# A change to a kernel

A Trainium2 kernel in Tile. Each change is traced through the code before it is run; then its result is given, and at the end why.

## The inputs

From the reference program:

~~~python
D_MODEL = 1024
BATCH = 1
SEQ = 256
DEPTH = 2
CHUNK = 64
N_META = 16
D_CONV = 512
CONV_WIDTH = 31
N_HEADS = 8
Q_LORA = 256
KV_LORA = 128
NOPE_DIM = 64
ROPE_DIM = 32
QK_DIM = NOPE_DIM + ROPE_DIM
V_DIM = 64
ROPE_THETA = 10000.0
Q_BLOCK = 128
N_IN = 2 * D_CONV + Q_LORA + KV_LORA + ROPE_DIM + 2 * D_MODEL
PEER_HEADS = 8
PEER_QDIM = 256
PEER_HALF = PEER_QDIM // 2
N_KEYS = 128
N_EXPERTS = N_KEYS * N_KEYS
PEER_TOPK = 16
PEER_BLOCK = 256
EPS = 1e-6
MASK_VALUE = -1e30
PAD_CHUNK = 2 ** 30
kernel_name = 'hybrid_conv_mla_peer_trunk'
_drawn_inputs = setup_inputs
def setup_inputs(seed: int = 0) -> dict:
    key = jax.random.key(seed)
    ks = jax.random.split(key, 24)
    f32 = jnp.float32
    def w(k, shape, fan_in):
        return jax.random.normal(k, shape, f32) * (fan_in ** -0.5)
    def gain(k, shape):
        return 1.0 + 0.02 * jax.random.normal(k, shape, f32)
    def bias(k, shape):
        return 0.02 * jax.random.normal(k, shape, f32)
    return {
        'x': jax.random.normal(ks[0], (BATCH, SEQ, D_MODEL), f32),
        'meta_tokens': jax.random.normal(ks[1], (N_META, D_MODEL), f32),
        'mix_norm_g': gain(ks[2], (DEPTH, D_MODEL)),
        'w_in': w(ks[3], (DEPTH, D_MODEL, N_IN), D_MODEL),
        'conv_w': w(ks[4], (DEPTH, CONV_WIDTH, D_CONV), CONV_WIDTH),
        'conv_b': bias(ks[5], (DEPTH, D_CONV)),
        'conv_ln_g': gain(ks[6], (DEPTH, D_CONV)),
        'conv_ln_b': bias(ks[7], (DEPTH, D_CONV)),
        'w_conv_out': w(ks[8], (DEPTH, D_CONV, D_MODEL), D_CONV),
        'q_a_norm_g': gain(ks[9], (DEPTH, Q_LORA)),
        'w_uq': w(ks[10], (DEPTH, Q_LORA, N_HEADS * QK_DIM), Q_LORA),
        'kv_a_norm_g': gain(ks[11], (DEPTH, KV_LORA)),
        'w_ukv': w(ks[12], (DEPTH, KV_LORA, N_HEADS * (NOPE_DIM + V_DIM)), KV_LORA),
        'q_norm_g': gain(ks[13], (DEPTH, QK_DIM)),
        'k_norm_g': gain(ks[14], (DEPTH, QK_DIM)),
        'w_mla_out': w(ks[15], (DEPTH, N_HEADS * V_DIM, D_MODEL), N_HEADS * V_DIM),
        'w_out': w(ks[16], (DEPTH, D_MODEL, D_MODEL), D_MODEL),
        'ffn_norm_g': gain(ks[17], (DEPTH, D_MODEL)),
        'peer_wq': w(ks[18], (DEPTH, D_MODEL, PEER_HEADS * PEER_QDIM), D_MODEL),
        'peer_keys': w(ks[19], (DEPTH, PEER_HEADS, 2, N_KEYS, PEER_HALF), PEER_HALF),
        'peer_u': w(ks[20], (DEPTH, N_EXPERTS, D_MODEL), D_MODEL),
        'peer_v': w(ks[21], (DEPTH, N_EXPERTS, D_MODEL), D_MODEL),
    }
def setup_inputs(seed=0):
    import zlib
    import numpy as np
    out = dict(_drawn_inputs(seed))
    spreads = {}
    factors = {'mix_norm_g': 5.042,
     'conv_b': 3.018,
     'conv_ln_g': 5.179,
     'conv_ln_b': 6.083,
     'q_a_norm_g': 8.0,
     'kv_a_norm_g': 8.0,
     'q_norm_g': 8.0,
     'k_norm_g': 8.0,
     'ffn_norm_g': 8.0,
     'peer_wq': 2.835,
     'peer_keys': 2.827,
     'peer_u': 3.112,
     'peer_v': 2.811}
    for name, (base, spread) in spreads.items():
        noise = np.random.default_rng([zlib.crc32(name.encode()), seed]).standard_normal(out[name].shape)
        drawn = base * np.exp(spread * noise) if base else spread * noise
        out[name] = jnp.asarray(drawn.astype(out[name].dtype))
    for name, factor in factors.items():
        out[name] = (out[name] * factor).astype(out[name].dtype)
    return out
~~~

## The kernel

This version passes the check below. Parts that the changes do not touch are left out, as marked.

~~~python
from contextlib import ExitStack
import concourse.bass as bass
import concourse.tile as tile
from concourse import mybir
from concourse._compat import with_exitstack
F32 = mybir.dt.float32
F32R = mybir.dt.float32r
F16 = mybir.dt.float16
I32 = mybir.dt.int32
U32 = mybir.dt.uint32
AF = mybir.ActivationFunctionType
OP = mybir.AluOpType
AX = mybir.AxisListType
PSUM = bass.MemoryType.PSUM
D = 1024
NL = 2
META = 16
T = 272
NH = 8
KW = 31
EPS = 1e-6
NEG = -3.0e38
WS = 16384.0
TAPS = [6, 6, 7, 8] + [9] * 12
KD = 21
# ... lines 26 to 42 stand in the diff
RW = (0.585, 0.51)
C_MIX, C_FFN, C_CW, C_CB, C_LG, C_LB, C_QA, C_KVA, C_QN, C_KN = 0, 8, 16, 140, 144, 148, 152, 154, 155, 156
N_COLS = 157
QT = ((16, 128), (144, 128), (0, 16))
@with_exitstack
def trunk_kernel(ctx: ExitStack, tc: tile.TileContext, a: dict, out: bass.AP, dbg=None, stop=None):
    nc = tc.nc
    V, S, G, PE = nc.vector, nc.scalar, nc.gpsimd, nc.tensor
    ctx.enter_context(tc.manual_schedule())
    pp = ctx.enter_context(tc.tile_pool(name="persist", bufs=1))
    def mm(o, l, r, start, stop):
        PE.matmul(o, l, r, start=start, stop=stop, skip_group_check=True)
    srcs = []
    for l in range(NL):
        srcs += [a["w_in"][l, i] for i in range(14)]
        srcs += [a["w_mla"][l, i] for i in range(2)]
# ... lines 59 to 66 left out
    state = {"dma": 0, "use": 0}
# ... lines 68 to 70 left out
    def dma_to(n):
        while state["dma"] < min(n, len(ring)):
            k = ring[state["dma"]]
            v = k - n_l * NL + 64
            if v in (4, 9):
                r = state["pool"].tile([128, 2, 1024], F32, name="wr5")
            elif v >= 14 and v % 3 == 2:
                r = state["old"](v % 2).rearrange("p (a b) -> p a b", a=2)
            else:
                r = pp.tile([128, 2, 1024], F32, name="wraw", bufs=RAW)
# ... lines 81 to 85 left out
            state["dma"] += 1
    def peek_w(n):
        k = state["use"] + n
        return raws[k // 2][:, k % 2]
    def next_w():
        k = state["use"]
        state["use"] += 1
        if k % 2 == 0:
            if k // 2 in ring:
                dma_to(ring.index(k // 2) + RAW)
            state["w"] = raws[k // 2][:, 0]
            return state["w"]
        state["w"] = raws.pop(k // 2)[:, 1]
        return state["w"]
    hT = pp.tile([128, 8, T], F32, name="hT")
    cols = [pp.tile([128, N_COLS], F32, name=f"cols{l}") for l in range(NL)]
    S.dma_start(cols[0], a["cols"][0])
    dma_to(1)
    for c, n in ((0, 1), (1, 1), (2, 2), (4, 2), (6, 2)):
        nc.sync.dma_start(hT[:, c:c + n], a["hT"][:, c:c + n])
        nc.sync.dma_start(first[0][:, :, c * 128:(c + n) * 128], srcs[0][:, :, c * 128:(c + n) * 128])
    dma_to(RAW)
    warm = pp.tile([128, 1], F32, name="warm")
# ... lines 109 to 113 left out
    ident = pp.tile([128, 128], F32, name="ident")
    V.tensor_scalar(ident, di, 0.0, None, op0=OP.is_equal)
    cs_.close()
    io = pp.tile([128, 128], F32, name="io")
    G.iota(io, pattern=[[1, 128]], base=0, channel_multiplier=0, allow_small_or_imprecise_dtypes=True)
    ioh = pp.tile([128, 128, 2], F16, name="ioh")
    V.tensor_copy(ioh, io[:, :, None].to_broadcast([128, 128, 2]))
    io16 = pp.tile([128, 16, 16], F16, name="io16")
    V.tensor_copy(io16, io[:, 0:16, None].to_broadcast([128, 16, 16]))
    ones = pp.tile([128, 128], F32, name="ones")
    V.memset(ones, 1.0)
    strip = pp.tile([128, 31], F32, name="strip")
    V.memset(strip, 0.0)
    V.memset(strip[:, 15:16], 1.0)
    kone = pp.tile([128, 128], F32, name="kone")
    V.memset(kone, 0.0)
    V.memset(kone.rearrange("p (g x) -> p g x", g=4)[:, :, 8:10], 1.0)
    strip2 = pp.tile([128, 32], F32, name="strip2")
    V.memset(strip2, 0.0)
    V.memset(strip2[0:64, 15:16], 1.0)
    V.memset(strip2[64:128, 16:17], 1.0)
    ec = pp.tile([128, 2], F32, name="ec")
    V.memset(ec[:, 0:1], 0.0)
    V.memset(ec[:, 1:2], EPS)
    for g in range(4):
# ... lines 139 to 145 stand in the diff
    wlo = pp.tile([128, 256], F32, name="wlo")
    def rsqrt(pool, x, shape, y):
        run_all(rsqrt_steps(pool, x, shape, y))
        return y
    def run_all(g):
        for _ in g:
            pass
    RK = 64.0 / 9
    def rsqrt_steps(pool, x, shape, y):
        w = pool.tile([128, T], F32, name="rq_w")
        n = 1
        for s_ in shape[1:]:
            n *= s_
        w = w[:, :n]
        if len(shape) == 3:
            w = w.rearrange("p (a b) -> p a b", a=shape[1])
        V.tensor_scalar(y.bitcast(I32), x.bitcast(I32), -0.5, float(0x5f3759df), op0=OP.mult, op1=OP.add)
        V.tensor_tensor(w, y, y, op=OP.mult)
        V.tensor_tensor(w, w, x, op=OP.mult)
        yield
        V.scalar_tensor_tensor(w, w, -10.0 / 3, w, op0=OP.add, op1=OP.mult)
        V.scalar_tensor_tensor(y, w, 5.0, y, op0=OP.add, op1=OP.mult)
        yield
        V.scalar_tensor_tensor(w, y, -4.5 / 64, y, op0=OP.mult, op1=OP.mult)
        V.tensor_tensor(w, w, x, op=OP.mult)
        V.scalar_tensor_tensor(y, w, 1.5, y, op0=OP.add, op1=OP.mult)
        yield
    def dump(name, ap):
        if dbg is not None and name in dbg:
            nc.sync.dma_start(dbg[name], ap)
    def scaled(xg, l, c, base, c0):
        S.activation(xg[:, c, c0:], hT[:, c, c0:], AF.Copy, scale=cols[l][:, base + c:base + c + 1])
    def square(sq, c, c0):
        S.activation(sq[:, c, c0:], hT[:, c, c0:], AF.Square)
# ... lines 180 to 182 left out
    for l in range(NL):
        last = l == NL - 1
        t0 = META if last else 0
        TQ = T - t0
        qtiles = QT[:2] if last else QT
# ... lines 188 to 200 left out
            def tile(shape, dt, name, **kw):
                return (tw if name in ("sq", "kh", "g0", "g1") else mpa if name in MIXQ else mpb).tile(shape, dt, name=name, **kw)
        zs = ExitStack()
        zp = zs.enter_context(tc.tile_pool(name=f"z{l}", bufs=1, space=PSUM))
# ... lines 205 to 217 left out
        xg, sq = big("xg", [8, T]), big("sq", [8, T])
# ... lines 219 to 222 left out
        qh, kh = pp.tile([128, 8, T], F32, name="xh"), mp.tile([128, 8, T], F32, name="kh")
# ... lines 224 to 227 left out
        for c in range(8):
            if carry:
                V.tensor_add(hT[:, c, carry[2]:], hT[:, c, carry[2]:], carry[0][c])
# ... lines 231 to 233 left out
        for g in range(4):
            g_ = slice(32 * g, 32 * g + 2)
            V.tensor_copy(seln[g_], ident[g_, 32 * g:32 * g + 2, None].to_broadcast([2, 2, 128]))
# ... lines 237 to 241 left out
        else:
            p = zp.tile([128, 512], F32, name="z", bufs=3)
            for _ in range(11):
                mm(p[:, 0:128], ones, ones, True, True)
# ... lines 246 to 256 left out
        def ztile(c0, x=None):
            x = xg if x is None else x
            n = T - c0
            w_ = next_w()
            p = zp.tile([128, 512], F32, name="z", bufs=3)
            for c in range(8):
                mm(p[:, :n], w_[:, c * 128:(c + 1) * 128], x[:, c, c0:], c == 0, c == 7)
            return p[:, :n]
        def ztile2():
            ws = [next_w(), next_w()]
            ps = [zp.tile([128, 512], F32, name="z", bufs=3) for _ in range(2)]
            for c in range(8):
                for w_, p in zip(ws, ps):
                    mm(p[:, :T], w_[:, c * 128:(c + 1) * 128], xg[:, c], c == 0, c == 7)
            return [p[:, :T] for p in ps]
        def sums(dst, src, n):
            for c in range(n):
                mm(dst, ones, src[:, c], c == 0, c == n - 1)
# ... lines 275 to 292 left out
        def attention():
# ... lines 294 to 307 left out
            def qhead(h):
                pq = aps()
                for c in range(2):
                    mm(pq[:, :TQ], wuq[c][:, h * 128:(h + 1) * 128], cq[:, c, t0:], c == 0, c == 1)
# ... lines 312 to 321 left out
            def qsum(h):
                g = 32 * (h % 4)
                mm(st[g:g + 16, t0:], strip[0:96, 15 - h // 4:31 - h // 4], sks[h][0:96, :TQ], False, False)
            def ksum(p):
                mm(st[32 * p:32 * p + 16], strip2[:, 7:23], kps[p], False, p == 3)
# ... lines 327 to 330 left out
            mm(st, kone[64:96], sqr[64:96], True, False)
# ... lines 332 to 352 left out
            for p in range(4):
                pk = aps()
                mm(pk[:, :T], wuk[:, p * 128:(p + 1) * 128], cq[:, 2], True, True)
# ... lines 356 to 364 left out
            S.activation(kh[64:96], kr[64:96, None, :].to_broadcast([32, 8, T]), AF.Copy)
            for i, (q0, n) in enumerate(QT):
                pv = aps()
                mm(pv[:n], cq[:, 2, q0:q0 + n], wuv, True, True)
# ... lines 369 to 377 left out
            for i, (q0, n) in enumerate(QT):
                PE.transpose(pt[:n, i * 128:(i + 1) * 128], ss[:, q0:q0 + n], ident)
# ... lines 380 to 398 left out
            for i, (q0, n) in enumerate(QT):
                PE.transpose(pk[:, q0:q0 + n], rw[:n, i], ident[:n, :n])
# ... lines 401 to 404 left out
            for b in range(2):
                pbs = [aps() for _ in range(4)]
                for g in range(4):
                    g_ = slice(32 * g, 32 * g + 2)
                    mm(pbs[g][:, :T], seln[g_, b], rk[g_], True, True)
# ... lines 410 to 418 left out
            def score(p):
                b = [aps(), aps()]
                pss = [[b[e][:, 0:144] for e in range(2)], [b[e][:, 144:144 + T] for e in range(2)]]
                for e in range(2):
                    for i, (q0, n) in enumerate(QT[:2]):
                        mm(pss[i][e], qh[0:98, 2 * p + e, q0:q0 + n], kh[0:98, 2 * p + e, 0:q0 + n], True, True)
                return pss
            def softmax(p, pss):
# ... lines 427 to 430 left out
                for e in range(2):
                    for i in range(2):
                        V.tensor_reduce(mx[:, 2 * i + e:2 * i + e + 1], pss[i][e], axis=AX.X, op=OP.max)
# ... lines 434 to 448 left out
            def turn(p):
                pr, _ = PR.pop(p)
                p1, p2, p3 = aps(), aps(), aps()
                for e in range(2):
                    PE.transpose(p1[:, e * 256:e * 256 + 128], pr[0][:, e, 16:144], ident)
                    PE.transpose(p1[:, e * 256 + 128:e * 256 + 256], pr[1][:, e, 16:144], ident)
                for e in range(2):
                    PE.transpose(p2[:, e * 128:e * 128 + 128], pr[1][:, e, 144:272], ident)
                for e in range(2):
                    PE.transpose(p3[0:16, e * 256:e * 256 + 128], pr[0][:, e, 0:16], ident)
                    PE.transpose(p3[0:16, e * 256 + 128:e * 256 + 256], pr[1][:, e, 0:16], ident)
# ... lines 460 to 468 left out
            def mix(p):
                t1, t2, t3 = TP.pop(p)
                po = aps()
                def o_(e):
                    return po[e * 64:e * 64 + 64, 16:272]
                def hs(e):
                    return slice((2 * p + e) * 64, (2 * p + e) * 64 + 64)
                for e in range(2):
                    mm(o_(e), vt[0][:, hs(e)], t1[:, e], True, False)
                for e in range(2):
                    mm(o_(e)[:, 128:256], vt[1][:, hs(e)], t2[:, e], False, False)
                for e in range(2):
                    mm(o_(e), vt[2][0:16, hs(e)], t3[:, e], False, True)
                return po
            def out_(p, po):
                S.activation(oo[:, 0, p, 16:], po[:, 16:272], AF.Copy)
                rests.append((p, po))
            def rest():
                while rests:
                    p, po = rests.pop()
                    V.tensor_tensor(oo[:, 1, p, 16:], po[:, 16:272], oo[:, 0, p, 16:].bitcast(F32), op=OP.subtract)
            def meta_score():
                pm = aps()
                pmv = pm[0:16, 0:128].rearrange("p (h k) -> p h k", h=8)
                for h in range(NH):
                    mm(pmv[:, h], qh[0:98, h, 0:16], kh[0:98, h, 0:16], True, True)
                return pmv
            def meta_softmax(pmv):
                sm_ = mp.tile([16, 8, 16], F32, name="sm_")
                V.tensor_tensor(sm_, pmv, sc[0:16, 2, :, None].to_broadcast([16, 8, 16]), op=OP.mult)
                mxm = mp.tile([16, 8], F32, name="mxm")
                V.tensor_reduce(mxm, sm_, axis=AX.X, op=OP.max)
                V.tensor_tensor(sm_, sm_, mxm[:, :, None].to_broadcast([16, 8, 16]), op=OP.subtract)
                S.activation(sm_, sm_, AF.Exp)
                V.tensor_reduce(mxm, sm_, axis=AX.X, op=OP.add)
                V.reciprocal(mxm, mxm)
                V.tensor_tensor(sm_, sm_, mxm[:, :, None].to_broadcast([16, 8, 16]), op=OP.mult)
                return sm_
            def meta_turn(sm_):
                pt = aps()
                for h in range(NH):
                    PE.transpose(pt[0:16, h * 16:h * 16 + 16], sm_[:, h], ident[0:16, 0:16])
# ... lines 511 to 513 left out
            def meta_mix(tm):
                po = aps()
                for h in range(NH):
                    mm(po[(h % 2) * 64:(h % 2) * 64 + 64, (h // 2) * 16:(h // 2) * 16 + 16],
                       vt[2][0:16, h * 64:h * 64 + 64], tm[:, h], True, True)
                pov = po[:, 0:64].rearrange("p (c t) -> p c t", c=4)
                S.activation(oo[:, 0, :, 0:16], pov, AF.Copy)
                return pov
            def meta_rest(pov):
                V.tensor_tensor(oo[:, 1, :, 0:16], pov, oo[:, 0, :, 0:16].bitcast(F32), op=OP.subtract)
            for x in range(11):
                p = x // 2
                if x % 2 == 0:
                    if p < 4:
                        ps = score(p)
                    if p >= 2:
                        po = mix(p - 2)
                    yield
                    if p >= 2:
                        out_(p - 2, po)
# ... lines 534 to 538 left out
                else:
# ... lines 540 to 542 left out
                    if not last:
# ... lines 544 to 554 left out
                    if not last and x == 1:
# ... lines 556 to 558 left out
            if not last:
# ... lines 560 to 566 left out
        def conv(n, cs=(0, 1, 2, 3)):
            for _ in range(n):
# ... lines 569 to 579 left out
        def conv2():
# ... lines 581 to 587 left out
            for _ in range(2):
# ... lines 589 to 598 left out
        def high(i, n):
            w_ = peek_w(n)
# ... lines 601 to 609 left out
            elif x in (0, 1):
                if not xhs_:
                    xhs_.append(pp.tile([128, 8 * T], F32, name="xh"))
# ... lines 613 to 617 left out
            parts[i] = hi.bitcast(F32R), lo.bitcast(F32R), w_
            S.activation(parts[i][0], w_, AF.Copy)
            if i in (21, 23, 25, 27):
                S.activation(parts[i][1], w_, AF.Copy, scale=-1.0)
        def low(i):
            hi, lo, w_ = parts[i]
            if i in (21, 23, 25, 27):
                G.dma_start(lo, w_, accum_op=OP.add)
            else:
                (G if i in (20, 22, 24, 26) else V).tensor_tensor(lo, w_, hi.bitcast(F32), op=OP.subtract)
        def three(i, p, xs, wc, cs, first, end, mid=None):
            hi, lo, _ = parts[i]
            for c in cs:
                s_ = slice((wc + c) * 128, (wc + c + 1) * 128)
                mm(p, hi[:, s_], xs[0][:, c, t0:], c == first, False)
                mm(p, lo[:, s_], xs[0][:, c, t0:], False, False)
                mm(p, hi[:, s_], xs[1][:, c, t0:], False, c == end)
# ... lines 635 to 644 left out
        def layernorm():
# ... lines 646 to 651 left out
            mm(st[:, :TQ], ones, tot, True, True)
# ... lines 653 to 656 left out
            for c in range(4):
                V.tensor_tensor(acc[:, c, t0:], acc[:, c, t0:], mu[:, :TQ], op=OP.subtract)
# ... lines 659 to 663 left out
            mm(st2[:, :TQ], ones, sqa[:, 0, t0:], True, True)
# ... lines 665 to 683 left out
            for c in range(4):
                V.tensor_tensor(uu[:, 1, c, t0:], acc[:, c, t0:], uu[:, 0, c, t0:].bitcast(F32), op=OP.subtract)
# ... lines 686 to 696 left out
        w_, z = next_w(), zp.tile([128, 512], F32, name="z", bufs=3)[:, :T]
        for c in range(8):
            e = 64 * (c % 2)
            mm(z[e:e + 64], w_[:, c * 128 + 64:(c + 1) * 128], xg[:, c], c < 2, c >= 6)
# ... lines 701 to 707 left out
        def taps(n, m, cs=(0, 1, 2, 3)):
            conv(n, cs)
            for _ in range(m):
# ... lines 711 to 713 left out
        for c in range(4):
# ... lines 715 to 731 left out
            if c == 2:
                xnh = big("uk", [8, T], F32R)
                xnl = mp.tile([128, 8, T], F32, name="un").bitcast(F32R)
                for k in range(8):
                    S.activation(xnh[:, k, t0:], xg[:, k, t0:], AF.Copy)
                    V.tensor_tensor(xnl[:, k, t0:], xg[:, k, t0:], xnh[:, k, t0:].bitcast(F32), op=OP.subtract)
# ... lines 738 to 751 left out
        for i in range(16):
# ... lines 753 to 783 left out
            else:
# ... lines 785 to 788 left out
                for _ in range((2, 0, 3, 0, 2)[lnk]):
# ... lines 790 to 815 left out
        xh = pp.tile([128, 8, T], F32, name="xh").bitcast(F32R)
        xl = mp.tile([128, 8, T], F32, name="kh").bitcast(F32R)
        def merge(i, ps):
            mgs = [mp.tile([128, T], F32, name="az", bufs=2)[:, :TQ] for _ in range(2)]
            for f, mg in enumerate(mgs):
# ... lines 821 to 823 left out
                S.activation(xh[:, c, t0:], mg, AF.Copy)
            for f, mg in enumerate(mgs):
                c = 2 * i + f
                V.tensor_tensor(xl[:, c, t0:], mg, xh[:, c, t0:].bitcast(F32), op=OP.subtract)
# ... lines 828 to 837 left out
        xp = (xh, xl)
        p2 = [zp.tile([128, 512], F32, name="z", bufs=3)[:, :TQ] for _ in range(2)]
# ... lines 840 to 842 left out
        xg, sq = big("xg", [8, T]), big("sq", [8, T])
        def residual(i):
            V.tensor_add(hT[:, i, t0:], hT[:, i, t0:], p2[i])
        xq = [mp.tile([128, 8, T], F32, name=f"g{x}", tag=f"g{x}").bitcast(F32R) for x in range(2)]
        def normal(i):
            scaled(xg, l, i, C_FFN, t0)
            S.activation(xq[0][:, i, t0:], xg[:, i, t0:], AF.Copy)
            V.tensor_tensor(xq[1][:, i, t0:], xg[:, i, t0:], xq[0][:, i, t0:].bitcast(F32), op=OP.subtract)
# ... lines 851 to 865 left out
        if stop == f"mix{l}":
            dump(stop, hT)
# ... lines 868 to 875 left out
        sp = scs.enter_context(tc.tile_pool(name=f"s{l}", bufs=1, space=PSUM, side="right"))
# ... lines 877 to 879 left out
        if not last:
# ... lines 881 to 893 left out
        def scores(i, qT_):
            p = sp.tile([128, 512], F32, name="sc", bufs=2)
            for k, (q0, n) in enumerate(QT[:2]):
                mm(p[:, k * 128:(k + 1) * 128], qT_[:, q0:q0 + n], keys[:, i], True, True)
            if not last:
                if i % 4 == 3:
                    ohp["m"] = sp.tile([128, 512], F32, name="scm")
                    for q in range(4):
                        mm(ohp["m"][32 * q:32 * q + 32, 0:128], qms[i // 4][:, q], keys[:, i - 3 + q], True, True)
            ps = [p[:, 0:128], p[:, 128:256]]
            if i >= 12:
                p_, ps[0] = ps[0], mp.tile([128, 128], F32, name="scs", bufs=4)
                S.activation(ps[0], p_, AF.Copy)
                if not last and i == 15:
                    m_, ohp["m"] = ohp["m"], mp.tile([128, 128], F32, name="tkm")
                    S.activation(ohp["m"], m_[:, 0:128], AF.Copy)
# ... lines 910 to 916 left out
            if not last and i % 4 == 3:
                rows.append((svm[:, i // 4], sim[:, i // 4], ohp["m"][:, 0:128], mp.tile([128, 128], F32, name="tkw2")))
# ... lines 919 to 921 left out
        def second(v_, i_, nh, scale, iv, tsd):
            r2 = ohp["r"]
# ... lines 924 to 933 left out
            S.activation(tx, it[:, :, :, None].to_broadcast([128, 2 * nh, 16, 16]), AF.Copy)
            cand = rt("cand", [nh, NC_])
            v0, v1 = v_[:, :, 0], v_[:, :, 1]
            V.tensor_tensor(cand[:, :, 0:16], v0[:, :, 0:1].to_broadcast([128, nh, 16]), v1, op=OP.add)
            for a0, n, w, o in ((1, 2, 8, 16), (3, 4, 4, 32)):
                V.tensor_tensor(cand[:, :, o:o + n * w].rearrange("p h (a b) -> p h a b", a=n),
                                v0[:, :, a0:a0 + n, None].to_broadcast([128, nh, n, w]),
                                v1[:, :, None, 0:w].to_broadcast([128, nh, n, w]), op=OP.add)
            V.tensor_tensor(cand[:, :, 48:50], v0[:, :, 7:8].to_broadcast([128, nh, 2]), v1[:, :, 0:2], op=OP.add)
            V.tensor_tensor(cand[:, :, 50:58], v0[:, :, 8:16], v1[:, :, 0:1].to_broadcast([128, nh, 8]), op=OP.add)
            yield
            ts, po = rt("ts", [nh * 16]), rt("po", [nh * 16], I32)
            for h in range(0, nh, 2):
                top16([(ts[:, 16 * x:16 * x + 16], po[:, 16 * x:16 * x + 16].bitcast(U32), cand[:, x],
# ... lines 948 to 951 left out
            V.tensor_tensor(ce, t3, t3[:, :, 0:1].to_broadcast([128, nh, 16]), op=OP.subtract)
# ... lines 953 to 958 left out
            W_.tensor_scalar(q3, po, 3, None, op0=OP.logical_shift_right)
            W_.tensor_scalar(q2, po, 2, None, op0=OP.logical_shift_right)
            W_.tensor_copy(nf, po)
# ... lines 962 to 970 left out
            V.tensor_reduce(sm, tsd, axis=AX.X, op=OP.add)
            V.reciprocal(sm, sm)
            V.tensor_tensor(tsd, tsd, sm[:, :, None].to_broadcast([128, nh, 16]), op=OP.mult)
# ... lines 974 to 976 left out
            V.tensor_tensor(e4, io16[:, None].to_broadcast(full), ab[:, :, None, :].to_broadcast(full), op=OP.is_equal)
# ... lines 978 to 982 left out
            e3 = e3.rearrange("p (q h) x -> p q h x", q=2)
            V.tensor_tensor(iv.rearrange("p q (h s) -> p q h s", h=nh), e3[:, :, :, 0:16], e3[:, :, :, 16:32], op=OP.add)
            yield
        def heads(k, b):
            if b == 0:
                ohp["ef"] = ohp["r"].tile([128, 4, 128], F32, name="ef")
                ohp["ew"] = ohp["r"].tile([128, 8, 2, 16], F32, name="ew")
            s_ = slice(8 * b, 8 * b + 8)
            o_ = slice(64 * b, 64 * b + 64)
            yield from second(sv[:, k, s_].rearrange("p (h s) b -> p h s b", s=2),
                              si[:, k, s_].rearrange("p (h s) b -> p h s b", s=2), 4, rsT[:, k:k + 1],
                              ohp["ef"][:, 0:2, o_], ohp["ew"][:, 4 * b:4 * b + 4, 1])
        ohp = {}
        r2s = ExitStack()
        ohp["r"] = r2s.enter_context(tc.tile_pool(name=f"r2{l}", bufs=1, side="right"))
        es = ExitStack()
# ... lines 999 to 1010 stand in the diff
        qms = {}
        xh = pp.tile([128, 8, T], F32, name="xh")
        for i in range(16):
            if 16 + i in parts:
                next_w()
                z = zp.tile([128, 512], F32, name="z", bufs=3)[:, :TQ]
                three(16 + i, z, xq, 0, range(8), 0, 7)
            else:
                z = ztile(t0)
            for k in {0: (2, 3), 1: (5,), 2: (4,), 3: (7,), 4: (6,), 5: (9,), 6: (8,), 7: (11,), 8: (10,)}.get(i, ()):
                high(16 + k, k - i - 1)
                low(16 + k)
            if i in EPLACE:
                k, n = early_[l][EPLACE[i][0]], EPLACE[i][1]
                raws[k] = (two(n).rearrange("p (a b) -> p a b", a=2) if n else
                           ep.tile([128, 2, 1024], F32, name=f"we{i}"))
# ... lines 1027 to 1029 left out
            if not last:
# ... lines 1031 to 1041 left out
            if i == 4 and not last:
                rsm = mp.tile([128, T], F32, name="sk", bufs=2)[:, 0:128]
                V.tensor_copy(rsm.rearrange("p (t h) -> p t h", h=8), rs[:, 0:16, None].to_broadcast([128, 16, 8]))
            if i == 8:
                pr_ = sp.tile([128, 512], F32, name="st")
                rsT = rpool.tile([128, 3], F32, name="rsT")
                nr = 2 if last else 3
                for k, (q0, n) in enumerate(QT[:2]):
                    PE.transpose(pr_[:, k * 128:(k + 1) * 128], rs[:, q0 - t0:q0 - t0 + n], ident)
                if not last:
                    PE.transpose(pr_[:, 256:384], rsm, ident)
            if i == 9:
                V.tensor_copy(rsT[:, 0:nr], pr_[:, 0:nr * 128].rearrange("p (k x) -> p k x", x=128)[:, :, 0])
            if i >= 8 and early and next(early, "end") == "end":
                early = None
                numbers(ohp["ew"], ohp["ef"], 0)
                spread(0, 0, nc.sync)
            if 4 <= i < 12:
                c = i - 4
                G.tensor_tensor(xh[:, c, t0:], xg[:, c, t0:], rs, op=OP.mult)
        if early:
            run_all(early)
            numbers(ohp["ew"], ohp["ef"], 0)
            spread(0, 0, nc.sync)
        scores(15, pend)
        h8 = lambda x: x.rearrange("p (h s) -> p h s", h=8)
        dump("sv", sv)
        dump("si", si)
        dump("hT", hT)
# ... lines 1071 to 1076 stand in the diff
        xs_ = ExitStack()
        xp = xs_.enter_context(tc.tile_pool(name=f"X{l}", bufs=1))
        X = [xp.tile([128, JS, N], F32, name="X")]
        def xr_(a, b, s_=slice(None)):
            ps = [(X[0][:, a:min(b, JS), s_], a, min(b, JS))] if a < JS else []
            if b > JS:
                a = max(a, JS)
                ps.append((X[1][:, a - JS:b - JS, s_], a, b))
            return ps
        def xj(j):
# ... lines 1087 to 1093 stand in the diff
        ws = ExitStack()
        pW = ws.enter_context(tc.tile_pool(name=f"W{l}", bufs=1, space=PSUM, side="right"))
        done = {"t": 0, "j": 0, "g": 0, "x": pW, "v": 0, "n": 0, "w": 0, "k": 0}
        def x_steps(i):
# ... lines 1098 to 1104 stand in the diff
                p = done["x"].tile([128, 512], F32, name="wp", bufs=2)
                for c in range(4):
                    k = 4 * d + c
                    PE.transpose(p[:, c * 128:(c + 1) * 128], xs[:, k * 128:(k + 1) * 128], ident)
                S.activation(xrs[i][:, d * 512:(d + 1) * 512], p, AF.Copy)
            yield
        def sum_heads(i):
            n = toks[i][1]
            done["p"] = pG.tile([128, 512], F32, name="xp")[:, 0:8 * n].rearrange("p (c t) -> p c t", c=8)
            for c in range(8):
                mm(done["p"][:, c], vac[i][:, c * 128:(c + 1) * 128], zs_[n], True, True)
        def put_back(i):
            h_ = hT[:, :, toks[i][0]:toks[i][0] + toks[i][1]]
            V.tensor_tensor(h_, h_, done["p"], op=OP.add)
        def routes():
            r2 = ohp["r"]
            if not last:
# ... lines 1122 to 1128 left out
            numbers(ohp["ew"], ohp["ef"], 1)
            spread(0, 1)
            for g in range(1, len(GROUPS[l])):
                spread(g, 0)
                spread(g, 1)
            done["g"] = 1
# ... lines 1135 to 1138 left out
            for k in range(2):
# ... lines 1140 to 1142 left out
                ew, ef = ohp["ew"], ohp["ef"]
                ts = ew[:, :, 1]
# ... lines 1145 to 1147 left out
                V.scalar_tensor_tensor(h8(ef[:, 3]), ts, WS, h8(ef[:, 2]), op0=OP.mult, op1=OP.subtract)
                if k == 0:
                    if not last:
                        yield
                        im = r2.tile([128, 2, 16], F32, name="im")
                        yield from second(mv, mi, 1, rsT[:, 2:3], im, iww[-1][:, :, 1])
                        V.scalar_tensor_tensor(iww[-1].bitcast(I32)[:, 0, 0], im[:, 0], 128.0, im[:, 1], op0=OP.mult, op1=OP.add)
                for _ in range(LAG[l][k]):
                    yield
                p = pW.tile([128, 512], F32, name="wp", bufs=2)
                for q in range(4):
                    PE.transpose(p[:, q * 128:(q + 1) * 128], ef[:, q], ident)
# ... lines 1160 to 1162 left out
        def wbuild():
            B0, B1 = n0 // 4, 64
            full = [128, 2, 128, 2]
            def pairs(q, b):
                return (idxT[:, q, 4 * b:4 * b + 4].rearrange("p (b t) -> p b t", t=2)[:, :, None, :]
                        .to_broadcast(full))
            def hots(b):
                E = [ohp["p"].tile(full, F16, name=f"ohE{q}", bufs=3) for q in range(2)]
                A_ = [ohp["p"].tile(full, F16, name=f"ohA{q}", bufs=3) for q in range(2)]
                for q in range(2):
                    V.tensor_tensor(E[q], ioh[:, None].to_broadcast(full), pairs(q, b), op=OP.is_equal)
# ... lines 1174 to 1178 left out
            def put(b4, p):
                J = done["j"]
# ... lines 1181 to 1186 left out
                done["t"] = 4 * b4 - n0 + 4
            done["w"] = 1
# ... lines 1189 to 1193 left out
            for b in range(B0, B1):
                A_, B_ = cur.pop(0)
                p = pW.tile([128, 512], F32, name="wp", bufs=2).rearrange("p (t j) -> p t j", t=4)
                for t in range(4):
                    for q in range(2):
                        mm(p[:, t], A_[q][:, t // 2, :, t % 2], B_[:, t // 2, :, t % 2], t + q == 0, t + q == 4)
# ... lines 1200 to 1204 left out
                yield
            put(B1 - 1, prev)
            yield
        mts, xhs = ExitStack(), ExitStack()
        def bg():
            yield from routes()
            r2s.close()
            rp.close()
            X.append(xhs.enter_context(tc.tile_pool(name=f"Xh{l}", bufs=1, side="right")).tile(
                [128, 128 - JS, N], F32, name="Xh"))
            ohp["g"] = mts.enter_context(tc.tile_pool(name=f"gl{l}", bufs=1, side="right"))
            oh = ExitStack()
            ohp["p"] = oh.enter_context(tc.tile_pool(name=f"oh{l}", bufs=1, side="right"))
            yield from wbuild()
            oh.close()
        jobs = [(i, m) for i, (_, n) in enumerate(toks) for m in range(n)]
# ... lines 1221 to 1227 stand in the diff
                if not free or k >= len(jobs):
                    return
                at = free.pop(0)
                if at in ("sq", "kh", "g0", "g1"):
                    g_ = two(at)
                elif not done["v"] and J0 + 3 * (k + 2) / RU[l][0] < at[1]:
                    g_ = x2[:, at[0] * N:at[0] * N + 2048]
                else:
                    return
                done["k"] += 1
                i, m = jobs[k]
                bufs[k], where[k] = g_, at
                if done["v"]:
                    G.tensor_copy(warm[0:1], state["w"][0:1, 0:1])
                G.indirect_dma_start(out=g_, out_offset=None, in_=a[f"uv{l}"],
                                     in_offset=bass.IndirectOffsetOnAxis(
                                         ap=iww[i].bitcast(I32)[:, m // 16, 0, m % 16:m % 16 + 1], axis=0))
            def add(i, m, r):
                s_ = m % 16
                m_ = am[i][:, m // 16, s_:s_ + 1]
                if m == 0:
                    V.tensor_scalar(vac[i], r, m_, None, op0=OP.mult)
# ... lines 1250 to 1263 stand in the diff
                m_ = am[i][:, m // 16, m % 16:m % 16 + 1]
                V.scalar_tensor_tensor(u_, u_, 1.0, xrs[i], op0=OP.mult, op1=OP.mult, accum_out=m_)
                yield
                if k:
                    add(*prev)
                    free.append(where.pop(k - 1))
                    gather()
                    if m == 3 and i:
                        (give if last else sum_heads)(i - 1)
                    if m == 5 and i:
                        (give_out if last else put_back)(i - 1)
                yield
                S.activation(m_, m_, AF.Gelu_apprx_tanh)
                S.activation(m_, m_, AF.Copy, scale=iww[i][:, m // 16, 1, m % 16:m % 16 + 1])
                prev = (i, m, r)
                yield
# ... lines 1280 to 1283 left out
        def some_gathers(r):
            nonlocal due
            due += r
            while due >= 1:
                due -= 1
                done["n"] += 1
                next(gs_, None)
        def evac(j0, A_):
            td, n = done["t"], A_.shape[1]
            x_ = xr_(j0, j0 + n)[0][0]
            if td < N:
                S.activation(x_[:, :, td:], A_[:, :, td:], AF.Gelu_apprx_tanh)
            if td:
                tmp = ohp["g"].tile([128, 3, N], F32, name="gl", bufs=2)[:, :n, :td]
                S.activation(tmp, A_[:, :, :td], AF.Gelu_apprx_tanh)
                V.tensor_tensor(x_[:, :, :td], tmp, x_[:, :, :td], op=OP.mult)
            done["j"] = j0 + n
# ... lines 1301 to 1303 left out
        for j in range(128):
# ... lines 1305 to 1307 left out
            for x, n in EPLACE.values():
                if n and j == 2 * EARLY[x] + 2:
                    done["free"].append(n)
                    done["gather"]()
            if jj == 0:
                late = A_
                A_ = pA.tile([128, 512], F32, name="A", bufs=5)[:, :3 * N].rearrange("p (j t) -> p j t", j=3)
            w_ = next_w()
            if jj == 1 and late is not None:
                evac(j - 4, late)
            for c in range(8):
                mm(A_[:, jj], w_[:, c * 128:(c + 1) * 128], xh[:, c, d0:], c == 0 and jj == 0, c == 7)
            dw += RW[l] if done["w"] else RB if done["g"] else 1
# ... lines 1321 to 1324 left out
                some_gathers(LULL[l][2] if LULL[l][0] <= j < LULL[l][1] else RU[l][j >= JE])
        run_all(b_)
        evac(126, A_[:, 0:2])
        ws.close()
        as2.close()
        vs, vs2 = ExitStack(), ExitStack()
        pV = vs.enter_context(tc.tile_pool(name=f"V{l}", bufs=1, space=PSUM, side="right"))
        pX = done["x"] = vs2.enter_context(tc.tile_pool(name=f"X{l}", bufs=1, space=PSUM))
        done["v"] = 1
        LJ = 128 - 2 * LASTP
        tail = 0 if last else 3
        rv = (3 * nj + 3 - done["n"] - 3 * tail) / (LJ - (8 if last else tail))
        if last:
            mts.close()
            tps = ExitStack()
            tpp = state["pool"] = tps.enter_context(tc.tile_pool(name="tp", bufs=1, side="right"))
# ... lines 1341 to 1347 stand in the diff
            def split(j):
                w_ = peek_w(j - (state["use"] - u0))
                x_ = j // 2 % 2 if j < 20 else (j - j // 4) % 3
                if x_ == 2:
                    if not spare:
                        spare.append(tpp.tile([128, 2, 1024], F32, name="wr5"))
                    hi, lo = [spare[0][:, x].bitcast(F32R) for x in range(2)]
                elif x_:
                    hi, lo = [tpp.tile([128, 1024], F32, name=x).bitcast(F32R) for x in ("vh", "vl")]
# ... lines 1357 to 1365 stand in the diff
                for h in hs:
                    mm(po[h], a_, w_[:, 512 * h:512 * h + 512], s0, end)
            def narrow(a_, w_, s0=False, end=False):
                for g in range(4):
# ... lines 1370 to 1393 stand in the diff
                if j % 4 == 0:
                    dma_to(ring.index(state["use"] // 2) + RAW + 1 + (j >= 28))
                w_ = next_w()
                four.append((j, w_))
                if three_parts(j):
                    hi, lo, ah, al = cut.pop(j)
# ... lines 1400 to 1406 stand in the diff
                    four = []
                if j == LJ // 2:
                    for c in range(8):
# ... lines 1410 to 1416 stand in the diff
                some_gathers(rv if j < LJ - tail else 3)
            run_all(gs_)
            vs2.close()
            split(127)
            ws_ = [next_w() for _ in range(2 * LASTP)]
            for j in range(LJ, 128):
                narrow(xj(j), ws_[j - LJ], False, j == 127)
            obs = two("sq").rearrange("p (n x) -> p n x", x=256)
# ... lines 1425 to 1431 stand in the diff
                        hi, lo, ah, al = cut[j]
# ... lines 1433 to 1439 stand in the diff
                for x in range(2):
                    ob = obs[:, 2 * h + x]
                    if x:
                        S.activation(ob, po[h][:, 256:512], AF.Copy)
                    else:
                        V.tensor_copy(ob, po[h][:, 0:256])
                    (S if x else nc.sync).dma_start(
                        out[0, 128:256, 512 * h + 256 * x:512 * h + 256 * x + 256], ob)
            tps.close()
        else:
            pos = [pV.tile([128, 512], F32, name=f"po{i}") for i in range(4)]
            pov = [pos[3 - c // 2][:, c % 2 * 256:c % 2 * 256 + N] for c in range(8)]
            for j in range(LJ):
                w_ = next_w()
                for c in range(8):
                    mm(pov[c], w_[:, c * 128:(c + 1) * 128], xj(j), j == 0 and c % 2 == 0, False)
                some_gathers(rv if j < LJ - tail else 3)
            run_all(gs_)
            vs2.close()
            ws_ = [next_w() for _ in range(2 * LASTP)]
            for c in range(8):
                if c == 5:
                    sum_heads(len(toks) - 1)
                    put_back(len(toks) - 1)
                for j in range(LJ, 128):
                    mm(pov[c], ws_[j - LJ][:, c * 128:(c + 1) * 128], xj(j), False, j == 127)
            carry = (pov, vs, d0)
            mts.close()
        xhs.close()
        if last:
# ... lines 1470 to 1472 left out
        if stop == f"peer{l}":
            dump(stop, hT)
            return
def _layout(inputs):
# ... lines 1477 to 1481 left out
    a["hT"] = c(h.T.reshape(8, 128, T).transpose(1, 0, 2))
# ... lines 1483 to 1487 left out
    def tiles(w, n):
        L, K, N = w.shape
        w = (w.reshape(L, K // 128, 128, N // (128 * n), n, 128).transpose(0, 3, 2, 4, 1, 5)
             .reshape(L, N // (256 * n), 2, 128, 1024))
# ... lines 1492 to 1497 left out
    L = w.shape[0]
# ... lines 1499 to 1531 left out
def kernel(**inputs):
# ... lines 1533 to 1536 left out
    aps = {k: nc.dram_tensor(k, v.shape, mybir.dt.from_np(v.dtype), kind="ExternalInput").ap()
# ... lines 1538 to 1543 left out
~~~

## The check

Each version is built for the chip and then run in the instruction-level simulator with its race detector on. The run must end, and the outputs must be finite and agree with the reference within bounds. A version can fail by a data race, a semaphore race, a deadlock, NaN or inf, wrong values, a read of memory that it has not written, or a refusal by the build. The simulator fills memory that was never written with NaN and refuses most reads of bytes that still belong to an earlier tile. Tile gives a tile its slot at its first write; tiles of one tag take their slots in the order in which the code first writes them, while other ready work may be reordered; a deadlock over slots is found when the kernel is built. The race detector takes semaphore waits and drains, with what follows from them, as order. Queue order serves between TensorE's matmuls and transposes, except in the row-tile case below; on another engine it does not order a compute instruction's write after an earlier compute instruction's read, whatever the distance. It also counts as data races, when nothing orders them, two engines on one PSUM bank and 32-partition quadrant, reads included; two matmuls from different row tiles of one tiling mode into one bank and quadrant; and two Pool instructions in which different Q7 cores both read or both write the same 16 partitions, the cores being counted from each operand's start partition. A wait on an engine's compute instruction covers its earlier compute instructions. Most reads of SBUF or PSUM bytes last written under another tensor's name are refused, padding included.

## Change 1, to the kernel above

~~~diff
--- before.py
+++ after.py
@@ -26,17 +26,17 @@
 TPG = (10, 11, 12, 13, 14, 15)
 SCALE = 96 ** -0.5
 NC_ = 58
-GROUPS = ((64, 32), (64, 32))
+GROUPS = ((64, 32), (64, 32, 8))
 EARLY = (0, 1, 2, 3, 8, 10, 12, 14, 16)
 EPLACE = {1: (4, None), 4: (0, "kh"), 5: (5, None), 7: (6, None), 8: (7, None), 9: (1, "sq"), 11: (8, None), 12: (2, "g0"), 13: (3, "g1")}
-JS = 63
+JS_ = (63, 66)
 MIXQ = {"xg", "uk", "qr", "rq_w", "rq_x", "rq_ym", "tkw0", "tkw1", "tkw2", "tkm", "sk", "scs", "qm",
         "wq0", "wq1", "seln", "upad", "acc", "sqa", "g0", "g1"}
 LASTP = 2
 RU = ((1.75, 1.45), (1.65, 1.33))
 JE = 30
 LULL = ((40, 48, 1.0), (0, 0, 0))
-XS = ((11, 7), (24, 20), (37, 33), (50, 46))
+XS = (((11, 7), (24, 20), (37, 33), (50, 46)), ((10, 6), (24, 20), (38, 34), (52, 48)))
 J0 = 3
 LAG = ((6, 5), (10, 3))
 RB = 0.85
@@ -139,7 +139,7 @@
         V.memset(ec[32 * g:32 * g + 8, 0:1], EPS / 256)
         V.memset(ec[32 * g:32 * g + 8, 1:2], 0.0)
     zs_ = {}
-    for n in (64, 32, 16):
+    for n in (64, 32, 16, 8):
         zs_[n] = pp.tile([128, n], F32, name=f"zs{n}")
         V.tensor_reduce(zs_[n], ident.rearrange("p (t h) -> p t h", t=n), axis=AX.X, op=OP.add)
     idxT = pp.tile([128, 3, 256], F16, name="idxT")
@@ -999,12 +999,18 @@
         ep = es.enter_context(tc.tile_pool(name=f"e{l}", bufs=1, side="right"))
         early = heads(0, 0)
         toks = [(META + sum(GROUPS[l][:g]), n) for g, n in enumerate(GROUPS[l])] + ([] if last else [(0, 16)])
-        iww = [pp.tile([128, n // 16, 2, 16], F32, name=f"iww{i}") for i, (_, n) in enumerate(toks)]
+        iww = [pp.tile([128, max(n // 16, 1), 2, min(n, 16)], F32, name=f"iww{i}") for i, (_, n) in enumerate(toks)]
         def numbers(ew, ef, x):
             h4 = lambda q: ef[:, q, 64 * x:64 * x + 64].rearrange("p (h s) -> p h s", h=4)
             V.scalar_tensor_tensor(ew.bitcast(I32)[:, 4 * x:4 * x + 4, 0], h4(0), 128.0, h4(1), op0=OP.mult, op1=OP.add)
         def spread(g, x, e=G):
             q0, n = toks[g]
+            if n == 8:
+                if x:
+                    for b in range(2):
+                        e.dma_start(iww[g].rearrange("(y b) o q s -> b y (o q) s", b=2)[b],
+                                    ohp["ew"][q0 - META:q0 - META + n, :, :, 8 * b:8 * b + 8])
+                return
             e.dma_start(iww[g][:, n // 32 * x:n // 32 * (x + 1)], ohp["ew"][q0 - META:q0 - META + n, 4 * x:4 * x + 4])
         behind = []
         pend = None
@@ -1071,6 +1077,7 @@
         scs.close()
         zs.close()
         mixs.close()
+        JS = JS_[l]
         d0 = META + sum(GROUPS[l])
         N = T - d0
         n0 = 256 - N
@@ -1087,7 +1094,10 @@
             return X[j >= JS][:, j - JS * (j >= JS)]
         gp = xs_.enter_context(tc.tile_pool(name=f"ga{l}", bufs=1))
         xrs, vac = {}, {}
-        am = [gp.tile([128, n // 16, 16], F32, name=f"am{i}") for i, (_, n) in enumerate(toks)]
+        if last:
+            xk = gp.tile([128, 8, 8], F32, name="xk")
+            V.tensor_copy(xk, xh[:, :, d0 - 8:d0])
+        am = [gp.tile([128, max(n // 16, 1), 16], F32, name=f"am{i}") for i, (_, n) in enumerate(toks)]
         as2 = ExitStack()
         pG = xs_.enter_context(tc.tile_pool(name=f"G{l}", bufs=1, space=PSUM))
         pA = as2.enter_context(tc.tile_pool(name=f"A{l}", bufs=1, space=PSUM))
@@ -1098,7 +1108,8 @@
             q0, n = toks[i]
             xs = vac[i] = gp.tile([128, 1024], F32, name="va", bufs=2)
             S.activation(xs.rearrange("p (c t h) -> p c t h", c=8, t=n),
-                         xh[:, :, q0:q0 + n, None].to_broadcast([128, 8, n, 128 // n]), AF.Copy)
+                         (xk if n == 8 else xh[:, :, q0:q0 + n])[:, :, :, None]
+                         .to_broadcast([128, 8, n, 128 // n]), AF.Copy)
             yield
             xrs[i] = gp.tile([128, 1024], F32, name="xr", bufs=2)
             for d in range(2):
@@ -1221,7 +1232,7 @@
         nj = len(jobs)
         def gathers():
             bufs, where = {}, {}
-            free = done["free"] = list(XS)
+            free = done["free"] = list(XS[l])
             x2 = X[0].rearrange("p j t -> p (j t)")
             def gather():
                 k = done["k"]
@@ -1250,14 +1261,15 @@
                 else:
                     V.scalar_tensor_tensor(vac[i], r, m_, vac[i], op0=OP.mult, op1=OP.add)
             done["gather"] = gather
-            for _ in range(len(XS)):
+            for _ in range(len(XS[l])):
                 gather()
             yield from x_steps(0)
             nx = iter(())
             for k, (i, m) in enumerate(jobs):
-                if m == 4 and i + 1 < len(toks):
+                m0 = 8 if last else 4
+                if m == m0 and i + 1 < len(toks):
                     nx = x_steps(i + 1)
-                if m in (4, 10):
+                if m in (m0, m0 + 6):
                     next(nx, None)
                 g_ = bufs.pop(k)
                 u_, r = g_[:, 0:1024], g_[:, 1024:]
@@ -1341,7 +1353,7 @@
             axy = pp.tile([128, 8 * T], F32, name="xh")
             po = [pV.tile([128, 512], F32, name=f"po{i}") for i in range(3)]
             cut = {}
-            state["old"] = lambda x: X[0].rearrange("p j t -> p (j t)")[:, 13 * N * x:13 * N * x + 2048]
+            state["old"] = lambda x: X[0].rearrange("p j t -> p (j t)")[:, 14 * N * x:14 * N * x + 2048]
             spare = []
             def three_parts(j):
                 return j >= 3 and (j % 2 == 1 if j < 20 else j % 4 > 0)
@@ -1357,9 +1369,9 @@
                 else:
                     hi, lo = [axy[:, 1024 * x:1024 * x + 1024].bitcast(F32R) for x in range(2)]
                 ah, al = [tpp.tile([128, 128], F32, name=x, bufs=3).bitcast(F32R) for x in ("ah", "al")]
-                S.activation(ah, xj(j)[:, 32:160], AF.Copy)
+                S.activation(ah, xj(j)[:, N - 128:N], AF.Copy)
                 S.activation(hi, w_, AF.Copy)
-                V.tensor_tensor(al, xj(j)[:, 32:160], ah.bitcast(F32), op=OP.subtract)
+                V.tensor_tensor(al, xj(j)[:, N - 128:N], ah.bitcast(F32), op=OP.subtract)
                 V.tensor_tensor(lo, w_, hi.bitcast(F32), op=OP.subtract)
                 cut[j] = hi, lo, ah, al
             def wide(a_, w_, hs, s0=False, end=False):
@@ -1370,24 +1382,28 @@
                     mm(po[2][32 * g:32 * g + 32, 0:256], a_[:, 0:32], w_[:, 256 * g:256 * g + 256], s0, end)
             def give(i):
                 q0, n = toks[i]
-                k = 128 // n
-                w = 1024 // k
+                k = min(128 // n, 4)
+                w, e = 1024 // k, 128 // k
                 p = pG.tile([128, 512], F32, name="xp")[:, 0:w]
                 for g in range(k):
-                    mm(p[n * g:n * g + n], zs_[n], vac[i][:, w * g:w * g + w], True, False)
+                    mm(p[e * g:e * g + n], zs_[n], vac[i][:, w * g:w * g + w], True, False)
                 for x in range(w // 128):
                     for g in range(k):
-                        mm(p[n * g:n * g + n, 128 * x:128 * x + 128], hT[:, g * w // 128 + x, q0:q0 + n], ident,
+                        mm(p[e * g:e * g + n, 128 * x:128 * x + 128], hT[:, g * w // 128 + x, q0:q0 + n], ident,
                            False, x == w // 128 - 1)
                 done["p"] = p
             def give_out(i):
                 q0, n = toks[i]
-                k = 128 // n
-                w = 1024 // k
+                k = min(128 // n, 4)
+                w, e = 1024 // k, 128 // k
                 ob = vac[i][:, 0:w]
-                S.activation(ob, done["p"], AF.Copy)
+                if e == n:
+                    S.activation(ob, done["p"], AF.Copy)
+                else:
+                    for g in range(k):
+                        S.activation(ob[e * g:e * g + n], done["p"][e * g:e * g + n], AF.Copy)
                 for g in range(k):
-                    S.dma_start(out[0, q0 - META:q0 - META + n, w * g:w * g + w], ob[n * g:n * g + n])
+                    S.dma_start(out[0, q0 - META:q0 - META + n, w * g:w * g + w], ob[e * g:e * g + n])
             four = []
             u0 = state["use"]
             for j in range(LJ):
@@ -1400,7 +1416,7 @@
                     for a_, b in ((ah, hi), (al, hi), (ah, lo)):
                         wide(a_, b, (0, 1))
                 else:
-                    wide(xj(j)[:, 32:160], w_, (0, 1), j == 0)
+                    wide(xj(j)[:, N - 128:N], w_, (0, 1), j == 0)
                 if j % 4 == 3:
                     for x, y in four:
                         narrow(xj(x), y, x == 0)
@@ -1410,7 +1426,7 @@
                         mm(po[c // 4][:, c % 4 * 128:c % 4 * 128 + 128], hT[:, c, 144:272], ident, False, False)
                     for x in range(2):
                         for g in range(4):
-                            mm(po[2][32 * g:32 * g + 32, 128 * x:128 * x + 128], hT[:, 2 * g + x, 112:144], ident,
+                            mm(po[2][32 * g:32 * g + 32, 128 * x:128 * x + 128], hT[:, 2 * g + x, d0:d0 + 32], ident,
                                False, False)
                 if three_parts(j + 3):
                     split(j + 3)
@@ -1425,7 +1441,7 @@
             ob = obs[:, 4]
             V.tensor_copy(ob, po[2][:, 0:256])
             for g in range(4):
-                nc.sync.dma_start(out[0, 96:128, 256 * g:256 * g + 256], ob[32 * g:32 * g + 32])
+                nc.sync.dma_start(out[0, d0 - META:128, 256 * g:256 * g + 256], ob[32 * g:32 * g + N - 128])
             for h in range(2):
                 for j in range(LJ, 128):
                     if j in cut:
@@ -1433,7 +1449,7 @@
                         for a_, b in ((ah, hi), (al, hi), (ah, lo)):
                             wide(a_, b, (h,), False, j == 127 and b is lo)
                     else:
-                        wide(xj(j)[:, 32:160], ws_[j - LJ], (h,))
+                        wide(xj(j)[:, N - 128:N], ws_[j - LJ], (h,))
                 if h == 0:
                     give(len(toks) - 1)
                     give_out(len(toks) - 1)
~~~

### Trace

1. Diff in order.
   - Layer-1 `GROUPS` gains 8; `JS_` and `XS` become per layer.
   - `zs_[8]` is added; `iww`/`am` get min/max shapes; `spread` gets an n==8 branch.
   - `JS` becomes local; `xk` saves 8 tokens of `xh`; `x_steps` reads `xk` when n is 8.
   - `m0` delays `x_steps(i+1)` in the last layer.
   - `state["old"]` uses 14 rows.
   - Slices become `N-128:N`; `give`/`give_out` get pitch `e`; narrow residual and output rows follow `d0`.

2. Sizes. Layer 1: d0 = 16+104 = 120, N = 152, n0 = 104, B0 = 26, and the last put gives `done["t"]` = 252-104+4 = 152 = N. An `A` tile uses 3*152 = 456 of 512 columns, one bank. X[0] has 66 rows, a multiple of 3, so `xr_(j0, j0 + n)[0]` never splits a triple. Layer 0 keeps 63 and N = 160.

3. Does the n=8 spread put routes on the right partitions? The destination view "(y b) o q s -> b y (o q) s" is [64, 2, 8] on partitions 2y+b. The source `ew[96:104, :, :, 8b:8b+8]` is [8, 8, 2, 8]. Both hold 1024 elements in order token, head, q, s. Partition = 16t + 2h + b, so token = p//16, which matches `zs_[8]` (t=8, h=16). The two DMAs cover every partition and both q planes, under the new `iww2`. The partition stays in the leading dim (step 2); the Trainium skill's DMA page faults only later dims that step partitions. It runs at x=1, after `numbers(..., 1)`; x=0 does nothing. Job indices m = 0..7 stay inside width 8.

4. Do gathers fit in X[0]? It has 66*152 = 10032 columns. Rows 10, 24, 38, 52 give 1520..3568, 3648..5696, 5776..7824 and 7904..9952: disjoint and inside. Is (10, 6) usable? For k=0, 3+6/1.65 = 6.64 < 6 is false. `free.pop(0)` has already happened, so the region is dropped, `k` stays 0, and three gathers start. Could `bufs.pop(k)` then miss? "kh", "sq", "g0", "g1" join at j = 2, 4, 6, 8, and job k's buffer is refilled during job k+1. At least three jobs are ahead from the start, so every pop finds its key.

5. Does a later deadline let a gather live into rows that `put` or `evac` writes? Rotating the new list: jobs 0,1,2 use rows 24,38,52; 3 kh, 4 sq, 5 g0, 6 row 24, 7 g1, 8 row 38, 9 row 52, 10 kh, 11 sq, 12 g0. Row 24 is refused at 13 (limit k ≤ 7). Then 13 g1, 14 row 38, 15 row 52, 16-19 tags. Row 38 is refused at 20 (limit 15), row 52 takes 20 (limit 22), and is refused at 25. Job 20 is last read at step 3*20+6 = 66: 44.55 by j=29, then 1.33 each, so about j=46. The old list with four starts also ends on job 20 in its last region and job 14 in the third. The last use has not moved, and `evac` of rows 51..53 is at j=55. The put body is left out, but its start is governed by unchanged route steps and rates.

6. Rotation of `va`, `xr`. Now there are three toks with bufs=2. In the last layer `x_steps(2)` starts at i=1, m=8 and takes vac[0]'s slot. `give(0)` was at m=3 and `give_out(0)` at m=5, both earlier. xrs[0] was last read at job 63; the new one is written at m=14. Tok 2 has m=0..7, so `give(1)` at 3 and `give_out(1)` at 5 occur.

7. Source of tok 2. About 175 steps pass by j=127, so job 72 lies in the value phase, where tag `xh` has become `axy`. `xk` was copied from `xh[:, :, 112:120]` before the j loop, and q0 = 16+96 = 112. The broadcast is [128, 8, 8, 16] = 1024. The transposes use `done["x"]` = pX, open until after `run_all(gs_)`. Banks: G 1, V 3, X 2. `x_steps(1)` runs at jobs 8 and 14, around j 20, with `xh` alive.

8. `state["old"]`: rows 0..13 and 14..27 (2048/152 = 13.47), pitch 2128. Could a weight load overwrite a row still to be read? Before, the windows ended at rows 12 and 25; now at 13 and 27. Row 13 shares narrow group 12..15 with row 12, and 27 shares 24..27 with 25. Both were already last read by `narrow` at j=15 and j=27, and loads come at j multiples of 4 or at an even-pair `next_w`. A load after the old last read is therefore after the new one. Closed without the value of RAW.

9. `give(2)`: k=4, w=256, e=32. `p[32g:32g+8]` starts a group with zs_[8]; each g sits in its own quadrant, so the start bit clears only its own bank × quadrant, as the Trainium skill's PSUM page describes. The hT products then add on the same columns, chunk 2g+x. All have K=128, so no row-tile conflict. `give_out` copies only the 8 written partitions per quadrant, and starts 0/32/64/96 are legal. The DMA reads just those. For n=64 and 32, e equals n and the old values return.

10. Coverage. Wide uses columns 24:152, tokens 144..271. Narrow uses 0:32, tokens 120..151, residual `hT[..., 120:152]`; output is 24 rows, 104..127. Groups write 0..63, 64..95, 96..103. Every row is written once.

11. Space. Layer 1: X[0] goes from 40320 to 40128 bytes, `Xh` from 41600 to 37696, while `xk` adds 256 and `am2` 64. `zs8` adds 32 against `persist`. The pool total cannot be formed from the printed lines.

12. Forecast. The riskiest access is the tok-2 read in the value phase, closed by `V.tensor_copy(xk, xh[:, :, d0 - 8:d0])` before `axy` takes the slot. Next is the row-52 gather region, whose last use stays at job 20. No fault is found; small residual risk lies in space and in the strided DMA. It is expected to pass.

Verdict before the run: it passes the check (chance of passing: 80 in 100).

### Result

The version passed the check. It also gave the right result on a Trainium2 chip.

## Why change 1 passed

A near version deadlocked:

~~~text
DeadlockException: Deadlock detected!
Tile xh_13078 (needed by I-13112, InstActivation from kernel.py::1369) is waiting for a slot of tag 'xh' (without tag= or offset=, a tile's tag is its name) of pool 'persist' (bufs=1); all of that tag's slots are held by xh_9353.
Tile sq_13155 (needed by I-13159, InstDMACopy from kernel.py::1249) is waiting for a slot of tag 'sq' (without tag= or offset=, a tile's tag is its name) of pool 'two1' (bufs=1); all of that tag's slots are held by sq_12990.
[cut]
~~~

From that version to this one:

~~~diff
--- before.py
+++ after.py
@@ -1095,4 +1095,7 @@
         gp = xs_.enter_context(tc.tile_pool(name=f"ga{l}", bufs=1))
         xrs, vac = {}, {}
+        if last:
+            xk = gp.tile([128, 8, 8], F32, name="xk")
+            V.tensor_copy(xk, xh[:, :, d0 - 8:d0])
         am = [gp.tile([128, max(n // 16, 1), 16], F32, name=f"am{i}") for i, (_, n) in enumerate(toks)]
         as2 = ExitStack()
@@ -1106,5 +1109,6 @@
             xs = vac[i] = gp.tile([128, 1024], F32, name="va", bufs=2)
             S.activation(xs.rearrange("p (c t h) -> p c t h", c=8, t=n),
-                         xh[:, :, q0:q0 + n, None].to_broadcast([128, 8, n, 128 // n]), AF.Copy)
+                         (xk if n == 8 else xh[:, :, q0:q0 + n])[:, :, :, None]
+                         .to_broadcast([128, 8, n, 128 // n]), AF.Copy)
             yield
             xrs[i] = gp.tile([128, 1024], F32, name="xr", bufs=2)
~~~

The place most easily broken is the third group's source tokens. `x_steps(2)` is started at `m0` = 8 of group 1, job 72. That is step 2 + 3*72 = 218, while only about 175 steps run in the `for j in range(128)` loop, so it runs in the value phase. There, `axy = pp.tile([128, 8 * T], F32, name="xh")` asks for the single `xh` slot of pool `persist`.

The near version still read `xh[:, :, q0:q0 + n]` at that step. Its message says `xh_13078`, needed by an activation, waits while `xh_9353` holds the slot. By line position the activation is likely `S.activation(hi, w_, AF.Copy)` in `split`. The message does not name the holder's remaining reader; the two differing hunks make it likely the `x_steps` activation, written later in the code than the first write of `axy`. The old tile is kept until that read, and the read stands behind work that needs the slot. The waiting `sq_13155` gather is likely a consequence.

Here `V.tensor_copy(xk, xh[:, :, d0 - 8:d0])` takes tokens 112..119 before the projection loop, and `x_steps` reads `xk` when n is 8. The last read of the old `xh` then comes before `axy` is first written. The rule, one slot freed only after its last access, comes from the message and Tile's slot handling.

The trace in hindsight. The forecast was right. Step 7 decided it: job 72 falls in the value phase and `xk` is copied before it; step 12 named the same line.

Step 3, "the new `iww2`": that name is already used in layer 0, for the group `(0, 16)`. Step 7, "at jobs 8 and 14, around j 20": job 14 is step 44, 44/1.65 = 26.7 after `J0`, about j = 29; only job 8 is near j 18.

Step 5 rested on the left-out body of `put`. Step 8 reasoned about load times partly from left-out lines of `dma_to`. Step 11 could form no pool total; the build settles space. The passing run and the chip settle the strided DMA for these inputs.

To carry over. When a loop gains a group whose reads drift into a later phase, compare the last read of each single-slot tile with the first write of the next tile of its tag; a read written after that point can deadlock the build.
